# A change to a kernel

A Trainium2 kernel in Tile. Each change is traced through the code before it is run; then its result is given, and at the end why.

## The inputs

From the reference program:

~~~python
D_MODEL = 1024
BATCH = 1
SEQ = 512
DEPTH = 2
HEAD_DIM = 64
SB_HEADS = 6
RET_HEADS = 6
SB_WIDTH = SB_HEADS * HEAD_DIM
RET_WIDTH = RET_HEADS * HEAD_DIM
S5_WIDTH = D_MODEL - SB_WIDTH - RET_WIDTH
S5_GROUP_CH = 16
S5_GROUPS = S5_WIDTH // S5_GROUP_CH
S5_STATE = 64
D_MIX = SB_WIDTH + RET_WIDTH + S5_WIDTH
D_IN = 3 * SB_WIDTH + 4 * RET_WIDTH + S5_WIDTH
D_FF = ((8 * D_MODEL + 3 * 256 - 1) // (3 * 256)) * 256
CHUNK = 128
N_META = 16
PAD_FRONT = CHUNK - N_META
ROPE_BASE = 10000.0
RMS_EPS = 1e-6
kernel_name = "hymba_sb_retention_s5_hybrid"
_drawn_inputs = setup_inputs
def setup_inputs(seed: int = 0) -> dict:
    key = jax.random.key(seed)
    ks = jax.random.split(key, 24)
    f32 = jnp.float32
    def nrm(k, shape, scale):
        return scale * jax.random.normal(k, shape, f32)
    return {
        'x': nrm(ks[0], (BATCH, SEQ, D_MODEL), 1.0),
        'meta_tokens': nrm(ks[1], (N_META, D_MODEL), 1.0),
        'norm1_g': 1.0 + nrm(ks[2], (DEPTH, D_MODEL), 0.02),
        'w_in': nrm(ks[3], (DEPTH, D_MODEL, D_IN), D_MODEL ** -0.5),
        'sb_q_g': 1.0 + nrm(ks[4], (DEPTH, HEAD_DIM), 0.02),
        'sb_k_g': 1.0 + nrm(ks[5], (DEPTH, HEAD_DIM), 0.02),
        'ret_q_g': 1.0 + nrm(ks[6], (DEPTH, HEAD_DIM), 0.02),
        'ret_k_g': 1.0 + nrm(ks[7], (DEPTH, HEAD_DIM), 0.02),
        'ret_out_g': 1.0 + nrm(ks[8], (DEPTH, RET_WIDTH), 0.02),
        's5_lam_re': -0.5 + nrm(ks[9], (DEPTH, S5_GROUPS, S5_STATE), 0.01),
        's5_lam_im': math.pi * jnp.arange(S5_STATE, dtype=f32) + nrm(ks[10], (DEPTH, S5_GROUPS, S5_STATE), 0.01),
        's5_log_dt': jax.random.uniform(ks[11], (DEPTH, S5_GROUPS), f32, math.log(1e-3), math.log(1e-1)),
        's5_b_re': nrm(ks[12], (DEPTH, S5_GROUPS, S5_STATE, S5_GROUP_CH), (2 * S5_GROUP_CH) ** -0.5),
        's5_b_im': nrm(ks[13], (DEPTH, S5_GROUPS, S5_STATE, S5_GROUP_CH), (2 * S5_GROUP_CH) ** -0.5),
        's5_c_re': nrm(ks[14], (DEPTH, S5_GROUPS, S5_GROUP_CH, S5_STATE), (2 * S5_STATE) ** -0.5),
        's5_c_im': nrm(ks[15], (DEPTH, S5_GROUPS, S5_GROUP_CH, S5_STATE), (2 * S5_STATE) ** -0.5),
        's5_d': nrm(ks[16], (DEPTH, S5_WIDTH), 1.0),
        's5_w_glu': nrm(ks[17], (DEPTH, S5_WIDTH, S5_WIDTH), S5_WIDTH ** -0.5),
        'w_out': nrm(ks[18], (DEPTH, D_MIX, D_MODEL), D_MIX ** -0.5),
        'norm2_g': 1.0 + nrm(ks[19], (DEPTH, D_MODEL), 0.02),
        'w_gate': nrm(ks[20], (DEPTH, D_MODEL, D_FF), D_MODEL ** -0.5),
        'w_up': nrm(ks[21], (DEPTH, D_MODEL, D_FF), D_MODEL ** -0.5),
        'w_down': nrm(ks[22], (DEPTH, D_FF, D_MODEL), D_FF ** -0.5),
    }
def setup_inputs(seed=0):
    import zlib
    import numpy as np
    out = dict(_drawn_inputs(seed))
    spreads = {}
    factors = {'sb_q_g': 8.0,
     'sb_k_g': 8.0,
     'ret_q_g': 5.453,
     'ret_k_g': 5.286,
     'ret_out_g': 5.764,
     's5_lam_re': 64.0,
     's5_lam_im': 30.096,
     's5_log_dt': 31.4,
     's5_b_re': 43.872,
     's5_b_im': 43.472,
     's5_c_re': 42.568,
     's5_c_im': 42.696,
     'norm2_g': 2.967}
    for name, (base, spread) in spreads.items():
        noise = np.random.default_rng([zlib.crc32(name.encode()), seed]).standard_normal(out[name].shape)
        drawn = base * np.exp(spread * noise) if base else spread * noise
        out[name] = jnp.asarray(drawn.astype(out[name].dtype))
    for name, factor in factors.items():
        out[name] = (out[name] * factor).astype(out[name].dtype)
    return out
~~~

## The kernel

This version passes the check below. Parts that the changes do not touch are left out, as marked.

~~~python
import math
from contextlib import ExitStack
import concourse.bass as bass
import concourse.tile as tile
from concourse import mybir
from concourse._compat import with_exitstack
F32 = mybir.dt.float32
F32R = mybir.dt.float32r
BF16 = mybir.dt.bfloat16
AF = mybir.ActivationFunctionType
ALU = mybir.AluOpType
PSUM = bass.MemoryType.PSUM
P = 128
NM = 16
S = 512
T = NM + S
DM = 1024
KD = DM // P
DFF = 2816
NF = DFF // P
HALF = T // 2
NT_SLOTS = 60
AHEAD = 4
WLAG = 1000
LEAD = 200
HOP = 200
DMA = 3500
TICKS = 6
BANKS = 5
GROUPS = 7
HOLD = (2, 0)
WENG = (1, 1, 0)
EPS = 1e-6
Q = 4
NCH = T // Q
C_SQ, C_SK, C_SV, C_RQ, C_RK, C_RV, C_RG, C_U = 0, 384, 768, 1152, 1536, 1920, 2304, 2688
LAYERS = 2
OUT_PARTS = (((0, 1, 2), (6, 7), (3, 4, 5)), ((6, 7), (0, 1, 2), (3, 4, 5)))
FF_PARTS = (8, 8, 6)
KT0 = [0, 128, 256, 384, 400]
G_A = [(0, 0, 272, 0), (1, 128, 272, 272), (2, 256, 272, 416)]
G_B1 = [(0, 272, 528, 0), (1, 272, 528, 256)]
G_B2 = [(2, 272, 528, 0), (3, 384, 528, 256), (4, 512, 528, 400)]
def width(g):
    return g[-1][3] + g[-1][2] - g[-1][1]
PROJ = ("000111uu222333344445555", "uu000333311122244445555")
def proj_order(l):
    o, seen = [], {}
    for c in PROJ[l]:
        i = seen[c] = seen.get(c, -1) + 1
        if c == "u":
            o.append(("u", i))
        elif c in "012":
            o.append((("sq", "sk", "sv")[i], int(c)))
        else:
            o.append((("rq", "rk", "rv", "rg")[i], int(c) - 3))
    return o
def mlp_order():
    o, f0, late = [], 0, []
    for nf in FF_PARTS:
        for f in range(f0, f0 + nf):
            o += [("gate", f, f0, nf), ("up", f, f0, nf)]
            if f == f0:
                o += late
        late = [("down", m, f0, nf) for m in range(KD)]
        f0 += nf
    return o + late
COL = {"sq": C_SQ, "sk": C_SK, "sv": C_SV, "rq": C_RQ, "rk": C_RK, "rv": C_RV, "rg": C_RG, "u": C_U}
@with_exitstack
def hybrid_kernel(ctx, tc, A, out, dbg=None):
    nc = tc.nc
    busy = {"PE": 0.0, "V": 0.0, "SC": 0.0, "G": 0.0}
    now = [None]
    def spend(key, ns):
        t = now[0]
        start = max(busy[key], busy["PE"])
        if t:
            if key != t[3]:
                t[3], t[4] = key, t[1]
            start = max(start, t[4])
            t[1] = max(t[1], start + ns + HOP)
        busy[key] = start + ns
    class Timed:
        def __init__(self, eng, key, fixed, each):
            self.eng, self.key, self.fixed, self.each = eng, key, fixed, each
        def __getattr__(self, name):
            f = getattr(self.eng, name)
            def issue(*a, **k):
                o = k.get("out", a[0] if a else None)
                n = 1
                for d in o.shape[1:]:
                    n *= d
                spend(self.key, self.fixed + self.each * n)
                return f(*a, **k)
            return issue
    V = Timed(nc.vector, "V", 70, 1.05)
    SC = Timed(nc.scalar, "SC", 180, 0.7)
    G = Timed(nc.gpsimd, "G", 110, 2.1)
    def mm(out, lhsT, rhs, start, stop, more=False):
        n = out.shape[-1] / 2.4
        spend("PE", 2 * max(107.0, 2 * n) if rhs.dtype == F32 else max(107.0, n) + 3)
        nc.tensor.matmul(out, lhsT=lhsT, rhs=rhs, start=start, stop=stop, skip_group_check=more)
    class TE:
        @staticmethod
        def transpose(*a):
            spend("PE", 110)
            nc.tensor.transpose(*a)
    cp = ctx.enter_context(tc.tile_pool(name="cp", bufs=1))
    hp = ctx.enter_context(tc.tile_pool(name="hp", bufs=1))
    tp = ctx.enter_context(tc.tile_pool(name="tp", bufs=NT_SLOTS))
    gp = ctx.enter_context(tc.tile_pool(name="gp", bufs=6))
    vp = ctx.enter_context(tc.tile_pool(name="vp", bufs=2))
    wr = ctx.enter_context(tc.tile_pool(name="wr", bufs=2))
    wh = ctx.enter_context(tc.tile_pool(name="wh", bufs=3))
    wl = ctx.enter_context(tc.tile_pool(name="wl", bufs=3))
    mx = ctx.enter_context(tc.tile_pool(name="mx", bufs=8, space=PSUM))
    nc.scalar.preload_act_table_set("natural_log_exp_and_others")
    uid = [0]
    def nm(s):
        uid[0] += 1
        return f"{s}_{uid[0]}"
    def tt(s="t"):
        return tp.tile([P, T], F32, tag="t", name=nm(s))
    def bank(s="b"):
        return mx.tile([P, 512], F32, tag="mx", name=nm(s))
    tasks = []
    def spawn(gen, at=0.0):
        tasks.append([gen, at, None, None, 0.0])
    free = {"bank": BANKS, "group": GROUPS}
    def take(what, n):
        if free[what] < n:
            yield lambda: free[what] >= n
        free[what] -= n
    def banks(n):
        yield from take("bank", n)
    def freed(n, what="bank"):
        free[what] += n
    def tick(most=TICKS):
        done = 0
        for t in list(tasks):
            if done < most and t[1] <= busy["PE"] + LEAD and (t[2] is None or t[2]()):
                tasks.remove(t)
                now[0] = t
                t[3] = None
                try:
                    t[2] = next(t[0])
                    tasks.append(t)
                except StopIteration:
                    pass
                now[0] = None
                done += 1
        return done
    def drain(until=None):
        while tasks and not (until and until()):
            if not tick():
                later = [t[1] for t in tasks if t[2] is None or t[2]()]
                if not later:
                    raise RuntimeError("nothing can go on")
                busy["PE"] = max(busy["PE"], min(later) - LEAD)
    def R_(ap):
        return ap.bitcast(F32R)
    def dump(name, ap):
        if dbg is not None and name in dbg:
            nc.sync.dma_start(out=dbg[name], in_=ap)
    def const(shape, dt, name):
        return cp.tile(shape, dt, tag=name, name=name)
    ident = const([P, P], F32, "ident")
    G.memset(ident, 1.0)
    G.affine_select(out=ident, in_=ident, pattern=[[-1, P]], base=0, channel_multiplier=1,
                    compare_op=ALU.is_equal, fill=0.0)
    identb = const([P, P], BF16, "identb")
    V.tensor_copy(out=identb, in_=ident)
    masks = {}
    for name, g in (("A", G_A), ("B2", G_B2)):
        n = width(g)
        m = masks[n] = const([P, n], BF16, "mask" + name)
        G.memset(m, 0.0)
        for j, q0, q1, o0 in g:
            c = slice(o0, o0 + min(q1 - q0, P))
            G.affine_select(out=m[:, c], in_=m[:, c], pattern=[[1, c.stop - c.start]], base=q0 - KT0[j],
                            channel_multiplier=-1, compare_op=ALU.is_gt, fill=-1e30)
            if j == 4:
                G.affine_select(out=m[:, c], in_=m[:, c], pattern=[[0, c.stop - c.start]], base=KT0[4] - 4 * P,
                                channel_multiplier=1, compare_op=ALU.is_ge, fill=-1e30)
    keep = const([P, P], F32, "keep")
    G.memset(keep, 1.0)
    G.affine_select(out=keep, in_=keep, pattern=[[1, P]], base=0, channel_multiplier=-1,
                    compare_op=ALU.is_ge, fill=0.0)
    tri_f = tt("trif")
    G.memset(tri_f[:, :2 * P], -1.0)
    G.affine_select(out=tri_f[:, :P], in_=tri_f[:, :P], pattern=[[-1, P]], base=0, channel_multiplier=1,
                    compare_op=ALU.is_ge, fill=0.0)
    tri = const([P, P], F32R, "tri")
    V.tensor_copy(out=tri, in_=tri_f[:, :P])
    ones = const([P, P], F32R, "ones")
    V.tensor_copy(out=ones, in_=tri_f[:, P:2 * P])
    G.memset(tri_f[:, :P], 1.0 / DM)
    G.memset(tri_f[:, P:2 * P], 0.0)
    G.memset(tri_f[0:64, P:P + 64], 1.0 / 64)
    G.memset(tri_f[64:128, P + 64:2 * P], 1.0 / 64)
    meanw = const([P, P], F32R, "meanw")
    V.tensor_copy(out=meanw, in_=tri_f[:, :P])
    blk = const([P, P], F32, "blk")
    V.tensor_copy(out=blk, in_=tri_f[:, P:2 * P])
    bias = const([P, 2], F32, "bias")
    G.memset(bias[:, 0:1], EPS)
    G.memset(bias[:, 1:2], 1.0)
    epsb, oneb = bias[:, 0:1], bias[:, 1:2]
    cols = const([P, 98], F32, "cols")
    h = [hp.tile([P, T], F32, tag=f"h{k}", name=f"h{k}") for k in range(KD)]
    class Unit:
        def __init__(self, src, kt, c, lo_eng):
            self.src, self.kt, self.c, self.n, self.lo_eng = src, kt, c, kt * c, lo_eng
            self.r = wr.tile([P, 1024], F32, tag="wr", name=nm("wr"))
            self.a = self.b = None
        def load(self, i=0, pieces=1):
            k = slice(self.kt // pieces * i, self.kt // pieces * (i + 1))
            q = slice(self.c * k.start, self.c * k.stop)
            nc.sync.dma_start(out=self.r[:, q].rearrange("p (k c) -> p k c", c=self.c), in_=self.src[:, k, :])
            return q
        def split(self, q=None):
            if self.a is None:
                self.a = wh.tile([P, 1024], F32R, tag="wh", name=nm("wh"))
                self.b = wl.tile([P, 1024], F32R, tag="wl", name=nm("wl"))
            q = q or slice(0, self.n)
            r, a, b = self.r[:, q], self.a[:, q], self.b[:, q]
            SC.copy(out=a, in_=r)
            yield
            self.lo_eng.tensor_tensor(out=b, in0=r, in1=a.bitcast(F32), op=ALU.subtract)
        def start(self):
            self.parts = self.split()
            spawn(self.drive(), busy["PE"] + WLAG)
        def drive(self):
            yield
            for _ in self.parts:
                yield
        def use(self):
            for _ in self.parts:
                pass
            return tuple(t[:, :self.n].rearrange("p (k c) -> p k c", c=self.c) for t in (self.a, self.b))
    plan, units = [], []
    for l in range(LAYERS):
        for i, (n, p) in enumerate(proj_order(l)):
            plan.append((A["w_in"][l, COL[n] // P + p], KD, P, G if plan and WENG[i % len(WENG)] else V))
        for ks in OUT_PARTS[l]:
            for m in range(KD // 2):
                plan.append((A["w_out"][l, m, :, ks[0]:ks[0] + len(ks), :], len(ks), 2 * P, G if m % 2 else V))
        for kind, i, f0, nf in mlp_order():
            if kind == "down":
                plan.append((A["w_down"][l, i, :, f0:f0 + nf, :], nf, P, V))
            else:
                plan.append((A["w_gate" if kind == "gate" else "w_up"][l, i], KD, P, V))
    used, splits = [0], [0]
    def weight():
        i = used[0]
        used[0] += 1
        while len(units) < min(i + AHEAD, len(plan)):
            units.append(Unit(*plan[len(units)]))
            units[-1].load()
        while splits[0] < min(i + AHEAD - 1, len(plan)):
            units[splits[0]].start()
            splits[0] += 1
        w = units[i].use()
        units[i] = None
        return w
    def open_ps(nt, s="pj"):
        return [bank(s), bank(s)] if nt == T else [bank(s)]
    def spans(nt):
        return [(0, HALF), (HALF, HALF)] if nt == T else [(0, nt)]
    def mm3(ps, w, x, c0=0, nt=T, first=True, last=True, ticks=TICKS):
        a, b = w
        xh, xl = x
        kt = len(xh)
        for k in range(kt):
            for i, (wt, xt) in enumerate(((a, xh), (a, xl), (b, xh))):
                for p, (c, n) in zip(ps, spans(nt)):
                    mm(p[:, :n], lhsT=wt[:, k, :], rhs=xt[k][:, c0 + c:c0 + c + n],
                       start=first and k == 0 and i == 0, stop=last and k == kt - 1 and i == 2)
                tick(ticks)
    def split(src, n=T, lo_eng=None):
        a, b = tt("hi"), tt("lo")
        SC.copy(out=R_(a[:, :n]), in_=src[:, :n])
        (lo_eng or V).tensor_tensor(out=R_(b[:, :n]), in0=src[:, :n], in1=a[:, :n], op=ALU.subtract)
        return R_(a), R_(b)
    def slow_split(src, n=T, lo_eng=None):
        a, b = tt("hi"), tt("lo")
        SC.copy(out=R_(a[:, :n]), in_=src[:, :n])
        yield
        (lo_eng or V).tensor_tensor(out=R_(b[:, :n]), in0=src[:, :n], in1=a[:, :n], op=ALU.subtract)
        yield
        return R_(a), R_(b)
    def rs_from(ps, dst, c0, n):
        SC.activation(dst[:, c0:c0 + n], ps, AF.Ln, bias=epsb)
    def rs_exp(dst):
        SC.activation(dst, dst, AF.Exp, scale=-0.5)
    class Norm:
        def __init__(self, l, gcol):
            self.xh, self.xl = [], []
            self.rr, self.col = tt("R"), gcol + 8 * l
            self.acc = [tt("acc"), tt("acc")]
        def parts(self, k):
            a, b = tt("xh"), tt("xl")
            g = cols[:, self.col + k:self.col + k + 1]
            SC.activation(R_(a), h[k], AF.Copy, scale=g)
            V.scalar_tensor_tensor(out=R_(b), in0=h[k], scalar=g, in1=a, op0=ALU.mult, op1=ALU.subtract)
            self.xh.append(R_(a))
            self.xl.append(R_(b))
        def square(self, k):
            a, e = self.acc[k % 2], (G, V)[k % 2]
            if k < 2:
                SC.activation(a, h[k], AF.Square)
            else:
                s = tt("sq")
                SC.activation(s, h[k], AF.Square)
                e.tensor_tensor(out=a, in0=a, in1=s, op=ALU.add)
            if k == KD - 1:
                a, b = self.acc
                V.tensor_tensor(out=a, in0=a, in1=b, op=ALU.add)
                self.acc = split(a)
        def finish(self):
            a, b = self.acc
            for i in range(2):
                ps = bank("nps")
                c = slice(HALF * i, HALF * i + HALF)
                mm(ps[:, :HALF], lhsT=meanw, rhs=a[:, c], start=True, stop=False)
                mm(ps[:, :HALF], lhsT=meanw, rhs=b[:, c], start=False, stop=True)
                rs_from(ps[:, :HALF], self.rr, HALF * i, HALF)
            rs_exp(self.rr)
        @property
        def x(self):
            return self.xh, self.xl
    def headnorm(t, gcol):
        s = tt("hsq")
        SC.activation(s, t, AF.Square)
        yield
        yield from banks(2)
        pss = []
        for i in range(2):
            ps = bank("hps")
            mm(ps[:, :HALF], lhsT=blk, rhs=s[:, HALF * i:HALF * i + HALF], start=True, stop=True)
            pss.append(ps)
        yield
        for i, ps in enumerate(pss):
            rs_from(ps[:, :HALF], s, HALF * i, HALF)
        rs_exp(s)
        yield
        freed(2)
        V.scalar_tensor_tensor(out=t, in0=t, scalar=cols[:, gcol:gcol + 1], in1=s, op0=ALU.mult, op1=ALU.mult)
        yield
    def sigmoid(dst, src, scale):
        SC.activation(dst, src, AF.Exp, scale=-scale)
        SC.activation(dst, dst, AF.Ln, bias=oneb)
        SC.activation(dst, dst, AF.Exp, scale=-1.0)
    def s5_scalars():
        W = 16
        w = cp.tile([P, 13 * W], F32, tag="s5w", name="s5w")
        dt, x, th, kf, t1, t2, den, fr, fi, sn, cs, q2, pw = (w[:, W * i:W * i + W] for i in range(13))
        big = cp.tile([P, 25 * W], F32, tag="s5p", name="s5p")
        cu, su, mg, ar, ai = (big[:, 5 * W * i:5 * W * i + 5 * W] for i in range(5))
        e = V
        def mul(o, a, b):
            e.tensor_tensor(out=o, in0=a, in1=b, op=ALU.mult)
        def add(o, a, b):
            e.tensor_tensor(out=o, in0=a, in1=b, op=ALU.add)
        def sub(o, a, b):
            e.tensor_tensor(out=o, in0=a, in1=b, op=ALU.subtract)
        def aff(o, a, m, c):
            e.tensor_scalar(out=o, in0=a, scalar1=m, scalar2=c, op0=ALU.mult, op1=ALU.add)
# ... lines 369 to 374 left out
        MAGIC = 12582912.0
# ... lines 376 to 399 left out
        def cmul(o, a, b):
            mul(t1, m_(cu, a), m_(cu, b))
            mul(t2, m_(su, a), m_(su, b))
            sub(m_(cu, o), t1, t2)
            mul(t1, m_(cu, a), m_(su, b))
            mul(t2, m_(su, a), m_(cu, b))
            add(m_(su, o), t1, t2)
            mul(m_(mg, o), m_(mg, a), m_(mg, b))
# ... lines 408 to 415 left out
        V.reciprocal(out=den, in_=den)
# ... lines 417 to 427 left out
    def s5_params(l, engines, scal, par):
        def on(eng):
            return (lambda o, a, b, op=op: eng.tensor_tensor(out=o, in0=a, in1=b, op=op)
                    for op in (ALU.mult, ALU.add, ALU.subtract))
# ... lines 432 to 435 left out
        nc.sync.dma_start(out=braw[:, :512], in_=A["bc"][l])
        now[0][1] = max(now[0][1], busy["PE"]) + DMA
        yield
        def v3(a):
            return a.rearrange("p (t c) -> p t c", c=16)
        def bc(a):
            return a.rearrange("p (t o) -> p t o", o=1).to_broadcast([P, 8, 16])
        def powers(m0, n):
            return (t.rearrange("p (m l t) -> p l t m", l=LAYERS, t=8)[:, l, :, m0:m0 + n, None].to_broadcast([P, 8, n, 16])
                    for t in (ar, ai))
        def wide(a, n):
            return a[:, :, None, :].to_broadcast([P, 8, n, 16])
        def v4(a, n):
            return a[:, :P * n].rearrange("p (t m c) -> p t m c", m=n, c=16)
# ... lines 450 to 461 left out
        def inputs(ri):
# ... lines 463 to 466 left out
            for hf in range(2):
                G.memset(ws[hf], 0.0)
            mul(v4(x1, Q), wide(bbi if ri else bbr, Q), pr)
            mul(v4(x2, Q), wide(bbr if ri else bbi, Q), pi)
            yield
            for q in range(2):
                r = slice(64 * q, 64 * q + 64)
                for hf in range(2):
                    o = ws[hf][r, :512].rearrange("p (m c) -> p m c", c=32)[:, :, 16 * q:16 * q + 16]
                    a, b = (x[r, 256 * hf:256 * hf + 256].rearrange("p (m c) -> p m c", c=16) for x in (x1, x2))
                    (add if ri else sub)(o, a, b)
            yield
            for hf in range(2):
                yield from banks(1)
                ps = bank("wps")
                for t in range(4):
                    TE.transpose(ps[:, P * t:P * t + P], ws[hf][:, P * t:P * t + P], ident)
# ... lines 484 to 486 left out
                yield
                freed(1)
            over.append("inputs")
        def outputs():
            c_r, c_i = v3(braw[:, 2 * P:3 * P]), v3(braw[:, 3 * P:4 * P])
            for hf in range(2):
                for ri in range(2):
                    gg[ri, hf] = gp.tile([P, 640], F32, tag="g", name=nm("gg"))
                    G.memset(gg[ri, hf], 0.0)
            for ri in range(2):
                mul, add, sub = on(engines[ri])
                pr, pi = powers(0, 5)
                x1, x2 = (gp.tile([P, 640], F32, tag="g", name=nm("gx")) for _ in range(2))
                mul(v4(x1, 5), wide(c_r, 5), pi if ri else pr)
                mul(v4(x2, 5), wide(c_i, 5), pr if ri else pi)
                yield
                for q in range(2):
                    r = slice(64 * q, 64 * q + 64)
                    for hf in range(2):
                        o = gg[ri, hf][r, :].rearrange("p (m c) -> p m c", c=32)[:, :, 16 * q:16 * q + 16]
                        a, b = (x[r, 320 * hf:320 * hf + 320].rearrange("p (m c) -> p m c", c=16) for x in (x1, x2))
                        if ri:
                            V.scalar_tensor_tensor(out=o, in0=a, scalar=-1.0, in1=b, op0=ALU.mult, op1=ALU.subtract)
                        else:
                            sub(o, a, b)
                yield
# ... lines 513 to 520 left out
            for hf in range(2):
                yield from banks(1)
                ps = bank("kps")
                for t in range(4):
                    for ri in range(2):
                        mm(ps[0:32, P * t:P * t + P], lhsT=bbd[ri][:, 32 * (4 * hf + t):32 * (4 * hf + t) + 32],
                           rhs=gg[ri, hf][:, 160 * t:160 * t + P], start=ri == 0, stop=ri == 1)
                tz[hf] = tt("tz")
# ... lines 529 to 534 left out
                yield
                freed(1)
            over.append("outputs")
        def phasors(hf):
            eng = engines[hf]
# ... lines 540 to 544 left out
            st = cp.tile([P, 16], F32, tag=f"st{hf}", name=nm("st"))
            sr, si = st[:, 0:4], st[:, 4:8]
            ua, ub = st[:, 8:12], st[:, 12:16]
            eng.tensor_copy(out=sr, in_=m_(cu, 4)[:, 4 * hf:4 * hf + 4])
            eng.tensor_copy(out=si, in_=m_(su, 4)[:, 4 * hf:4 * hf + 4])
# ... lines 550 to 568 left out
            ph[hf] = (pr, pi)
            over.append("phasors")
        yield
        rho = cp.tile([P, 8], F32, tag="rho", name=nm("rho"))
# ... lines 573 to 575 left out
        yield lambda: len(over) == 5
        par.append((we, gg, tz, ph, rho))
    def s5_mix(l, u, par, ys):
        we, gg, tz, ph, rho = par
        n3 = lambda t: t.rearrange("p (t n) -> p t n", n=NCH)
        for hf in range(2):
            ut = u[hf]
            uc = tt("uc")
            for t in range(4):
                for j in range(Q):
                    (SC.copy if (t + j) % 2 else V.tensor_copy)(
                        out=n3(uc)[32 * (3 - j):32 * (3 - j) + 32, t, :],
                        in_=ut[32 * t:32 * t + 32, :].rearrange("p (n q) -> p n q", q=Q)[:, :, j])
# ... lines 589 to 591 left out
            for b in range(2):
                yield from banks(2)
                es = []
                for ri in range(2):
                    ps = bank("es")
                    for t in range(2):
                        mm(ps[:, NCH * t:NCH * t + NCH], lhsT=we[ri, hf][:, P * (2 * b + t):P * (2 * b + t) + P],
                           rhs=n3(uc)[:, 2 * b + t, :], start=True, stop=True)
                    es.append(ps)
                yield
                c = slice(HALF * b, HALF * b + HALF)
                er, ei = es[0][:, :HALF], es[1][:, :HALF]
                V.tensor_tensor(out=fr[:, c], in0=er, in1=pr[:, c], op=ALU.mult)
# ... lines 605 to 607 left out
                yield
                freed(2)
                G.tensor_tensor(out=fr[:, c], in0=fr[:, c], in1=y1[:, c], op=ALU.add)
                G.tensor_tensor(out=fi[:, c], in0=fi[:, c], in1=y2[:, c], op=ALU.subtract)
# ... lines 612 to 629 left out
            for b in range(2):
                yield from banks(1)
                ps = bank("yps")
                for t in range(2):
                    o, tq = NCH * t, 2 * b + t
                    mm(ps[:, o:o + NCH], lhsT=tz[hf][:, P * tq:P * tq + P], rhs=n3(uc)[:, tq, :], start=True, stop=False)
                    for ri, x in ((0, xr), (1, xi)):
                        mm(ps[:, o + 1:o + NCH], lhsT=gg[ri, hf][:, 160 * tq + 32:160 * tq + 160],
                           rhs=n3(x)[:, tq, 0:NCH - 1], start=False, stop=ri == 1)
                yield
                for t in range(2):
# ... lines 641 to 647 left out
                    yield
                freed(1)
            dump(f"ys{l}{hf}", y)
            y3 = tt("y3")
# ... lines 652 to 654 left out
            V.tensor_tensor(out=y3, in0=y3, in1=y, op=ALU.mult)
            V.tensor_scalar(out=y3, in0=y3, scalar1=-25.0, scalar2=None, op0=ALU.max)
            yield
            sigmoid(y3, y3, 2.0 * math.sqrt(2.0 / math.pi))
            yield
            V.tensor_tensor(out=y, in0=y, in1=y3, op=ALU.mult)
            ys.append(y)
            yield
    def s5_glu(l, ys, res):
# ... lines 664 to 668 left out
        for y in ys:
            x.append((yield from slow_split(y)))
        xh, xl = [a for a, _ in x], [b for _, b in x]
        for m in range(2):
            yield from banks(2)
            ps = open_ps(T)
            mm3(ps, tuple(a[:, :, P * m:P * m + P] for a in w), (xh, xl), ticks=0)
            yield
            g = tt("glu")
            for p, (c, n) in zip(ps, spans(T)):
                V.tensor_scalar(out=g[:, c:c + n], in0=p[:, :n], scalar1=-40.0, scalar2=None, op0=ALU.max)
            yield
            freed(2)
            sigmoid(g, g, 1.0)
            yield
            V.tensor_tensor(out=g, in0=g, in1=ys[m], op=ALU.mult)
            res.append(g)
            yield
    def sb_group(q, k, r, g, gi, place, hl, ws):
        n = width(g)
        yield from banks(1)
        zp = bank("z")
        m = masks.get(n)
        if m is not None:
            mm(zp[:, :n], lhsT=identb, rhs=m, start=True, stop=False)
        for j, q0, q1, o0 in g:
            mm(zp[:, o0:o0 + q1 - q0], lhsT=k[r, KT0[j]:KT0[j] + P], rhs=q[r, q0:q1],
               start=m is None and j == g[0][0], stop=j == g[-1][0], more=m is None)
        yield
        z = zp[:, :n]
# ... lines 699 to 703 left out
        s = tt("sp")
        V.scalar_tensor_tensor(out=s[:, :n], in0=z, scalar=0.0, in1=e[:, :n], op0=ALU.max, op1=ALU.add)
        yield
        hl[gi] = yield from slow_split(s, n, G)
        for part in range(2):
            mm(zp[:, :n], lhsT=tri, rhs=hl[gi][part][:, :n], start=False, stop=True, more=True)
        behind = [(j, q0, q1, o0, i) for j, q0, q1, o0 in g for i in place if i > j]
        if any(place[t[4]][0] not in hl for t in behind):
            yield lambda: all(place[t[4]][0] in hl for t in behind)
        for j, q0, q1, o0, i in behind:
            g1, o1, p0 = place[i]
            a = max(q0, p0)
            for part in range(2):
                mm(zp[:, o0 + a - q0:o0 + q1 - q0], lhsT=ones, rhs=hl[g1][part][:, o1 + a - p0:o1 + q1 - p0],
                   start=False, stop=True, more=True)
        yield
        SC.activation(e[:, :n], z, AF.Exp)
        yield
        freed(1)
        ws[gi] = yield from slow_split(e, n, G)
    def sb_head(q, k, v, hh, o):
        r = slice(64 * hh, 64 * hh + 64)
        def weights(groups):
            hl, ws = {}, {}
            place = {j: (gi, o0, q0) for gi, g in enumerate(groups) for j, q0, q1, o0 in g}
            for gi, g in enumerate(groups):
                spawn(sb_group(q, k, r, g, gi, place, hl, ws), now[0][1])
            return ws
        started = []
        sets = ((G_A,), (G_B2, G_B1))
        yield from take("group", len(sets[0]))
        started.append(weights(sets[0]))
        for groups in sets:
            ws = started[-1]
            if groups is sets[0]:
                yield from take("group", len(sets[1]))
                started.append(weights(sets[1]))
            yield lambda: len(ws) == len(groups)
            yield from banks(1)
            av = bank("av")
            todo = sorted(((gi, t) for gi, g in enumerate(groups) for t in g), key=lambda x: x[1][0])
            qa, qb = todo[0][1][1], todo[0][1][2]
            for n, (gi, (j, q0, q1, o0)) in enumerate(todo):
                for part in range(2):
                    mm(av[:, q0 - qa:q1 - qa], lhsT=v[:, j, hh, :], rhs=ws[gi][part][:, o0:o0 + q1 - q0],
                       start=n == 0 and part == 0, stop=n == len(todo) - 1 and part == 1)
            ws.clear()
            yield
            freed(len(groups), "group")
            lo = tt("avl")
            SC.copy(out=lo[0:64, :qb - qa], in_=av[64:128, :qb - qa])
            yield
            V.tensor_tensor(out=o[r, qa:qb], in0=lo[0:64, :qb - qa], in1=av[0:64, :qb - qa], op=ALU.add)
            yield
            freed(1)
    def vparts(vt):
        v = vp.tile([P, 1280], F32R, tag="v", name=nm("v"))
        v4 = v.rearrange("p (j h c) -> p j h c", h=2, c=P)
        for j0, nj in ((0, 4), (4, 1)):
            yield from banks(1)
            ps = bank("vps")
            for j in range(nj):
                TE.transpose(ps[:, P * j:P * j + P], vt[:, KT0[j0 + j]:KT0[j0 + j] + P], ident)
            yield
            pv = ps[:, :P * nj].rearrange("p (j h d) -> p j h d", h=2, d=64)
            for hh in range(2):
                SC.copy(out=v4[:, j0:j0 + nj, hh, 0:64], in_=pv[:, :, hh, :])
            yield
            for hh in range(2):
                V.tensor_tensor(out=v4[:, j0:j0 + nj, hh, 64:128], in0=pv[:, :, hh, :],
                                in1=v4[:, j0:j0 + nj, hh, 0:64].bitcast(F32), op=ALU.subtract)
            yield
            freed(1)
        return v4
    def rotate(t, p, which):
        c, s, sw, m1 = tt("rc"), tt("rs"), tt("rsw"), tt("rm")
        nc.sync.dma_start(out=c, in_=A["rope"][which, p, 0])
        nc.sync.dma_start(out=s, in_=A["rope"][which, p, 1])
        for b in range(4):
            nc.sync.dma_start(out=sw[32 * b:32 * b + 32, :], in_=t[32 * (b ^ 1):32 * (b ^ 1) + 32, :])
        now[0][1] += DMA
        G.tensor_tensor(out=m1, in0=t, in1=c, op=ALU.mult)
        yield
        V.tensor_tensor(out=sw, in0=sw, in1=s, op=ALU.mult)
        V.tensor_tensor(out=m1, in0=m1, in1=sw, op=ALU.add)
        yield
        return m1
    def ret_pair(l, p, q, k, vt, gate, res):
        v = gp.tile([P, 640], F32, tag="g", name=nm("rv"))
        kt = tt("kt")
        for src, dst in ((vt, v), (k, kt)):
            yield from banks(1)
            ps = bank("rtp")
            for j in range(4):
                TE.transpose(ps[:, P * j:P * j + P], src[:, P * j:P * j + P], ident)
            yield
            SC.copy(out=dst[:, :512], in_=ps)
            yield
            freed(1)
        yield from banks(1)
        ps = bank("rtp")
        TE.transpose(ps[:NM, :P], vt[:, 512:528], ident)
        yield
        SC.copy(out=v[:NM, 512:640], in_=ps[:NM, :P])
        yield
        freed(1)
        st = tt("st")
        G.memset(st, 0.0)
        yield from banks(1)
        ps = bank("kv")
        for j in range(4):
            mm(ps[:, P * j:P * j + P], lhsT=kt[:, P * j:P * j + P], rhs=v[:, P * j:P * j + P], start=True, stop=True)
        yield
        for hh in range(2):
            r, c = slice(64 * hh, 64 * hh + 64), 64 * hh
            SC.copy(out=st[r, c:c + 64], in_=ps[r, c:c + 64])
        yield
        for j in range(1, 4):
            for hh in range(2):
                r, c = slice(64 * hh, 64 * hh + 64), P * j + 64 * hh
                V.tensor_tensor(out=st[r, c:c + 64], in0=st[r, c - P:c - P + 64], in1=ps[r, c:c + 64], op=ALU.add)
        yield
        freed(1)
        scs = []
        for hh in range(2):
            r = slice(64 * hh, 64 * hh + 64)
            sc = tt("sc")
            yield from banks(2)
            ps, ps2 = bank("sc"), bank("sc")
            for j in range(4):
                mm(ps[:, P * j:P * j + P], lhsT=k[r, P * j:P * j + P], rhs=q[r, P * j:P * j + P], start=True, stop=True)
            mm(ps2[:NM, :NM], lhsT=k[r, 512:528], rhs=q[r, 512:528], start=True, stop=True)
            yield
            V.tensor_tensor(out=sc[:, :512].rearrange("p (j c) -> p j c", c=P), in0=ps.rearrange("p (j c) -> p j c", c=P),
                            in1=keep[:, None, :].to_broadcast([P, 4, P]), op=ALU.mult)
            V.tensor_tensor(out=sc[:NM, 512:528], in0=ps2[:NM, :NM], in1=keep[:NM, :NM], op=ALU.mult)
            scs.append(sc)
            yield
            freed(2)
        yield from banks(2)
        op, op2 = bank("ro"), bank("ro")
        for j in range(5):
            n = P if j < 4 else NM
            d = op[:, P * j:P * j + n] if j < 4 else op2[:, :n]
            for hh in range(2):
                r = slice(64 * hh, 64 * hh + 64)
                mm(d[r], lhsT=v[:n, P * j + 64 * hh:P * j + 64 * hh + 64], rhs=scs[hh][:n, P * j:P * j + n],
                   start=True, stop=j == 0)
            if j:
                mm(d, lhsT=st[:, P * (j - 1):P * j], rhs=q[:, P * j:P * j + n], start=False, stop=True)
            if j == 2:
                yield
        o = tt("o")
        SC.copy(out=o[:, :512], in_=op)
        SC.copy(out=o[:, 512:528], in_=op2[:, :NM])
        yield
        freed(2)
        yield from headnorm(o, 80 + 3 * l + p)
        yield lambda: gate() is not None
        rg = gate()
        s = tt("sg")
        V.tensor_scalar(out=s, in0=rg, scalar1=-40.0, scalar2=None, op0=ALU.max)
        yield
        sigmoid(s, s, 1.0)
        yield
        G.tensor_tensor(out=s, in0=s, in1=rg, op=ALU.mult)
        yield
        V.tensor_tensor(out=o, in0=o, in1=s, op=ALU.mult)
        dump(f"ro{l}{p}", o)
        yield
        res.append(o)
    def load_h(k):
        nc.sync.dma_start(out=h[k], in_=A["h0"][k])
        if k == 0:
            nc.sync.dma_start(out=cols, in_=A["cols"])
            u = Unit(*plan[0])
            u.parts = ()
            for i in range(4):
                for _ in u.split(u.load(i, 4)):
                    pass
            units.append(u)
        elif k == 4:
            u = Unit(*plan[1])
            u.load()
            u.parts = u.split()
            units.append(u)
            u.use()
            splits[0] = 2
    nrm = Norm(0, 48)
    for k in range(KD):
        load_h(k)
        nrm.parts(k)
    for i in (90, 96):
        G.tensor_scalar(out=cols[:, i:i + 2], in0=cols[:, i:i + 2], scalar1=0.125, scalar2=None, op0=ALU.mult)
    for k in range(KD):
        nrm.square(k)
    par = []
    def first_params():
        yield
        scal.extend(s5_scalars())
        yield
        yield from s5_params(0, (V, G), scal, par)
    scal = []
    spawn(first_params())
    for l in range(LAYERS):
        got = {}
        mix = [None] * 8
        def proj(n, p):
            w = weight()
            ps = open_ps(T)
            mm3(ps, w, nrm.x)
            return ps
        def scaled(n, ps):
            t = tt(n)
            for b, (c, m) in zip(ps, spans(T)):
                V.tensor_tensor(out=t[:, c:c + m], in0=b[:, :m], in1=nrm.rr[:, c:c + m], op=ALU.mult)
            return t
        def after(n, p, t, l=l, got=got):
            yield
            if n in ("sq", "sk"):
                yield from headnorm(t, (90 if n == "sq" else 92) + l)
            elif n in ("rq", "rk"):
                yield from headnorm(t, (94 if n == "rq" else 96) + l)
                t = yield from rotate(t, p, 0 if n == "rq" else 1)
            elif n == "sv":
                yield lambda: p < 2 or (("done", p - 2, 0) in got and ("done", p - 2, 1) in got)
                t = yield from vparts(t)
            got[n, p] = t
        def sb_lane(hh, l=l, got=got, mix=mix):
            for p in range(3):
                yield lambda: all((n, p) in got for n in ("sq", "sk", "sv"))
                if ("sbo", p) not in got:
                    got["sbo", p] = tt("sbo")
                yield from sb_head(got["sq", p], got["sk", p], got["sv", p], hh, got["sbo", p])
                got["done", p, hh] = True
                if ("done", p, 1 - hh) in got:
                    dump(f"sb{l}{p}", got["sbo", p])
                    mix[p] = yield from slow_split(got["sbo", p])
        def ret_lane(l=l, got=got, mix=mix):
            for p in range(3):
                yield lambda: all((n, p) in got for n in ("rq", "rk", "rv"))
                res = []
                yield from ret_pair(l, p, got["rq", p], got["rk", p], got["rv", p], lambda: got.get(("rg", p)), res)
                mix[3 + p] = yield from slow_split(res[0])
        def s5_lane(l=l, got=got, mix=mix, par=par):
            yield lambda: ("u", 1) in got and bool(par)
            ys, so = [], []
            yield from s5_mix(l, [got["u", 0], got["u", 1]], par[0], ys)
            yield from s5_glu(l, ys, so)
            dump(f"so{l}", so[0])
            for i in range(2):
                mix[6 + i] = yield from slow_split(so[i])
        spawn(s5_lane())
        spawn(sb_lane(0))
        spawn(sb_lane(1))
        spawn(ret_lane())
        held = []
        for i, (n, p) in enumerate(proj_order(l)):
            held.append((n, p, proj(n, p)))
            if i == HOLD[l]:
                nrm.finish()
            if i >= HOLD[l]:
                for n, p, ps in held:
                    spawn(after(n, p, scaled(n, ps)), busy["V"])
                held = []
        last = l == LAYERS - 1
        c0, nt = (NM, S) if last else (0, T)
        def into_h(m, ps):
            for p, (c, n) in zip(ps, spans(nt)):
                d = h[m][:, c0 + c:c0 + c + n]
                V.tensor_tensor(out=d, in0=d, in1=p[:, :n], op=ALU.add)
# ... lines 975 to 992 left out
        mh, ml, gate = {}, {}, None
        for n, (kind, i, f0, nf) in enumerate(mlp_order()):
            w = weight()
            ps = open_ps(nt)
# ... lines 997 to 1015 left out
            for t, ps in ((a, gate), (b, ps)):
                for p, (c, m) in zip(ps, spans(nt)):
                    V.tensor_tensor(out=t[:, c:c + m], in0=p[:, :m], in1=rr[:, c0 + c:c0 + c + m], op=ALU.mult)
            s = tt("si")[:, :nt]
# ... lines 1020 to 1028 left out
    for m in range(KD):
        nc.sync.dma_start(out=out[m], in_=h[m][:, NM:])
_INS = ['x', 'meta_tokens', 'norm1_g', 'w_in', 'sb_q_g', 'sb_k_g', 'ret_q_g', 'ret_k_g', 'ret_out_g',
        's5_lam_re', 's5_lam_im', 's5_log_dt', 's5_b_re', 's5_b_im', 's5_c_re', 's5_c_im', 's5_d', 's5_w_glu',
        'w_out', 'norm2_g', 'w_gate', 'w_up', 'w_down']
_OUTS = [((KD, P, S), 'float32')]
def rope_tables():
    import numpy as np
    pos = np.arange(T, dtype=np.float32)
    inv = (np.float32(10000.0) ** (-np.arange(32, dtype=np.float32) / np.float32(32))).astype(np.float32)
    ang = (pos[:, None] * inv[None, :]).astype(np.float32).astype(np.float64)
    cos, sin = np.cos(ang).astype(np.float32).T, np.sin(ang).astype(np.float32).T
    lg = np.log1p(-np.exp2(-5.0 - np.arange(6)))
    t = np.zeros((2, 3, 2, P, T), np.float32)
    for p in range(3):
        for hh in range(2):
            for w, sign in ((0, 1.0), (1, -1.0)):
                d = np.exp(sign * lg[2 * p + hh] * np.arange(T))
                for b in range(2):
                    r = slice(64 * hh + 32 * b, 64 * hh + 32 * b + 32)
                    t[w, p, 0, r] = cos * d
                    t[w, p, 1, r] = (sin if b else -sin) * d
    return t
def layout(inputs):
# ... lines 1053 to 1055 left out
    L = LAYERS
    def blocks(w, m=P):
        l, r, n = w.shape
        return c(w.reshape(l, r // P, P, n // m, m).transpose(0, 3, 2, 1, 4))
    def states(x):
        return x.reshape(2, 8, 2, 64, 16).transpose(0, 2, 3, 1, 4).reshape(2, P, P)
    rows = [np.repeat(a["s5_log_dt"].reshape(16, 2), 64, axis=1), a["s5_lam_re"].reshape(16, P), a["s5_lam_im"].reshape(16, P),
            a["norm1_g"].reshape(16, P), a["norm2_g"].reshape(16, P), a["ret_out_g"].reshape(6, P), a["s5_d"].reshape(4, P)]
    rows += [np.tile(a[n], (1, 2)) for n in ("sb_q_g", "sb_k_g", "ret_q_g", "ret_k_g")]
# ... lines 1065 to 1074 left out
def kernel(**inputs):
# ... lines 1076 to 1079 left out
    from concourse.bass_utils import run_bass_kernel_spmd as _run
    nc = _bacc.Bacc("TRN2", target_bir_lowering=False, num_devices=1)
    arrays, args = {}, {}
    for name, a in layout(inputs).items():
        arrays[f"in_{name}_dram"] = a
        args[name] = nc.dram_tensor(f"in_{name}_dram", a.shape, _mybir.dt.from_np(a.dtype), kind="ExternalInput").ap()
    outs = []
    for i, (shape, dtype) in enumerate(_OUTS):
        dt = _mybir.dt.from_np(_np.dtype(dtype))
        outs.append(nc.dram_tensor(f"out_{i}_dram", shape, dt, kind="ExternalOutput").ap())
    with _tile.TileContext(nc, schedule_with_timeline_sim=True) as tc:
        hybrid_kernel(tc, args, outs[0])
    r = _run(nc, [arrays], core_ids=[0])
    return unlay(r.results[0]["out_0_dram"])
def unlay(o):
    import numpy as np
    return np.ascontiguousarray(np.asarray(o).reshape(DM, S).T)[None]
~~~

## The check

Each version is built for the chip and then run in the instruction-level simulator with its race detector on. The run must end, and the outputs must be finite and agree with the reference within bounds. A version can fail by a data race, a semaphore race, a deadlock, NaN or inf, wrong values, a read of memory that it has not written, or a refusal by the build. The simulator fills memory that was never written with NaN and refuses most reads of bytes that still belong to an earlier tile. Tile gives a tile its slot at its first write; tiles of one tag take their slots in the order in which the code first writes them, while other ready work may be reordered; a deadlock over slots is found when the kernel is built. The race detector takes semaphore waits and drains, with what follows from them, as order. Queue order serves between TensorE's matmuls and transposes, except in the row-tile case below; on another engine it does not order a compute instruction's write after an earlier compute instruction's read, whatever the distance. It also counts as data races, when nothing orders them, two engines on one PSUM bank and 32-partition quadrant, reads included; two matmuls from different row tiles of one tiling mode into one bank and quadrant; and two Pool instructions in which different Q7 cores both read or both write the same 16 partitions, the cores being counted from each operand's start partition. A wait on an engine's compute instruction covers its earlier compute instructions. Most reads of SBUF or PSUM bytes last written under another tensor's name are refused, padding included.

## Change 1, to the kernel above

~~~diff
--- before.py
+++ after.py
@@ -98,7 +98,8 @@
     G = Timed(nc.gpsimd, "G", 110, 2.1)
     def mm(out, lhsT, rhs, start, stop, more=False):
         n = out.shape[-1] / 2.4
-        spend("PE", 2 * max(107.0, 2 * n) if rhs.dtype == F32 else max(107.0, n) + 3)
+        t = 2 * max(107.0, 2 * n) if rhs.dtype == F32 else max(107.0, n) + 3
+        spend("PE", t / 2 if 64 in (rhs.shape[0], out.shape[0]) else t)
         nc.tensor.matmul(out, lhsT=lhsT, rhs=rhs, start=start, stop=stop, skip_group_check=more)
     class TE:
         @staticmethod
@@ -824,35 +825,39 @@
                 V.tensor_tensor(out=st[r, c:c + 64], in0=st[r, c - P:c - P + 64], in1=ps[r, c:c + 64], op=ALU.add)
         yield
         freed(1)
-        scs = []
-        for hh in range(2):
-            r = slice(64 * hh, 64 * hh + 64)
-            sc = tt("sc")
-            yield from banks(2)
-            ps, ps2 = bank("sc"), bank("sc")
-            for j in range(4):
-                mm(ps[:, P * j:P * j + P], lhsT=k[r, P * j:P * j + P], rhs=q[r, P * j:P * j + P], start=True, stop=True)
-            mm(ps2[:NM, :NM], lhsT=k[r, 512:528], rhs=q[r, 512:528], start=True, stop=True)
-            yield
+        scs = [tt("sc"), tt("sc")]
+        yield from banks(3)
+        pss, ps2 = [bank("sc"), bank("sc")], bank("sc")
+        def score(hh, j):
+            r, n = slice(64 * hh, 64 * hh + 64), P if j < 4 else NM
+            c = slice(P * j, P * j + n)
+            mm(pss[hh][:, c] if j < 4 else ps2[:n, :n], lhsT=k[r, c], rhs=q[r, c], start=True, stop=True)
+        def kept_last(sc):
+            V.tensor_tensor(out=sc[:NM, 512:528], in0=ps2[:NM, :NM], in1=keep[:NM, :NM], op=ALU.mult)
+        score(0, 4)
+        for j in range(4):
+            for hh in range(2):
+                score(hh, j)
+        yield
+        kept_last(scs[0])
+        for sc, ps in zip(scs, pss):
             V.tensor_tensor(out=sc[:, :512].rearrange("p (j c) -> p j c", c=P), in0=ps.rearrange("p (j c) -> p j c", c=P),
                             in1=keep[:, None, :].to_broadcast([P, 4, P]), op=ALU.mult)
-            V.tensor_tensor(out=sc[:NM, 512:528], in0=ps2[:NM, :NM], in1=keep[:NM, :NM], op=ALU.mult)
-            scs.append(sc)
-            yield
-            freed(2)
+        score(1, 4)
+        yield
+        kept_last(scs[1])
+        yield
+        freed(3)
         yield from banks(2)
         op, op2 = bank("ro"), bank("ro")
-        for j in range(5):
-            n = P if j < 4 else NM
-            d = op[:, P * j:P * j + n] if j < 4 else op2[:, :n]
+        tiles = [(j, P if j < 4 else NM, op[:, P * j:P * j + P] if j < 4 else op2[:, :NM]) for j in range(5)]
+        for j, n, d in tiles:
             for hh in range(2):
-                r = slice(64 * hh, 64 * hh + 64)
-                mm(d[r], lhsT=v[:n, P * j + 64 * hh:P * j + 64 * hh + 64], rhs=scs[hh][:n, P * j:P * j + n],
-                   start=True, stop=j == 0)
-            if j:
-                mm(d, lhsT=st[:, P * (j - 1):P * j], rhs=q[:, P * j:P * j + n], start=False, stop=True)
-            if j == 2:
-                yield
+                mm(d[64 * hh:64 * hh + 64], lhsT=v[:n, P * j + 64 * hh:P * j + 64 * hh + 64],
+                   rhs=scs[hh][:n, P * j:P * j + n], start=j in (0, 4), stop=True, more=True)
+        yield
+        for j, n, d in tiles[1:]:
+            mm(d, lhsT=st[:, P * (j - 1):P * j], rhs=q[:, P * j:P * j + n], start=False, stop=True, more=True)
         o = tt("o")
         SC.copy(out=o[:, :512], in_=op)
         SC.copy(out=o[:, 512:528], in_=op2[:, :NM])
~~~

### Trace

1. The diff, hunk by hunk.
 - `mm`: the Python cost handed to `spend("PE", ...)` is halved when 64 is the partition count of `rhs` or `out`. The emitted matmul is unchanged, but task interleaving shifts.
 - Scores: both `sc` tiles (tag "t") are made up front. `banks(3)` covers `pss[0]`, `pss[1]` and one shared `ps2` (tag "mx"). Loops become j outer, hh inner. `score(1, 4)` moves after the first vector reads; `freed(3)` closes.
 - Outputs: ten score-times-v matmuls come first into `op`/`op2`, with `start=j in (0, 4)`, `stop=True`, `more=True`. After a yield come four state matmuls with `start=False`.

2. Cost hunk. `rhs.shape[0]` and `out.shape[0]` are integers on every call: masks tiles, `xt[k][:, ...]` slices, `q[r, q0:q1]`. For a 128-column fp32 score, `t` = 2·max(107, 106.7) = 214 and the charge is 107. Only the times in `busy` and the ready times in `tick` move. Data dependences come from the emitted accesses, so the price alone cannot unorder two accesses. What it can move is how many tiles are live at once; step 8 takes that up.

3. Could interleaved scores put two row tiles into one bank? `k[r, c]` with hh=0 starts at partition 0, with hh=1 at 64, K=64: two row tiles that may run concurrently. j=0: `score(0,0)` writes `pss[0][:, 0:128]`, `score(1,0)` writes `pss[1][:, 0:128]`. j=2: columns 256:384 in the same two tiles. j=3: 384:512. Each tile is 512 fp32 = 2 KiB, one whole bank, and live tiles do not share a bank. Within `pss[0]` every writer is row tile 0; within `pss[1]` every writer is row tile 64. No collision there. Each uses `start=True`, clearing only bits; earlier finished columns keep their data, as the Trainium skill states for `first_mm`.

4. The shared `ps2` is the sharper case: `score(0, 4)` writes `ps2[:16,:16]` from row tile 0, and `score(1, 4)` writes the same bytes from row tile 64. Queue order would not serve between these. Between them stands `kept_last(scs[0])`, a VectorE read of `ps2[:NM, :NM]`, emitted before `score(1, 4)`. It needs a semaphore wait on `score(0, 4)` (read after write), and `score(1, 4)` needs one on that VectorE instruction (write after read). The chain PE → V → PE orders the two row tiles and the bank use. The second read, `kept_last(scs[1])`, follows `score(1, 4)` by read after write. Values: `scs[0]` receives head 0's block before it is overwritten, `scs[1]` head 1's. This suspicion closes on `kept_last(scs[0])`.

5. Does PE waiting on V make a cycle? Of this block's PE work, V's `kept_last(scs[0])` needs only `score(0, 4)`, emitted earlier on PE; it also needs `keep` and its `scs[0]` slot. The two 512-column multiplies need the eight scores, also earlier. Nothing that V needs is behind `score(1, 4)`. No cycle arises in this block itself. Operands are legal: VectorE takes one PSUM input with the SBUF `keep`, output in SBUF.

6. Written bits in `op`. j=0, hh=0, `start=True`, output partitions 0:64: clears the bank's bits in quadrants 0 and 1, writes columns 0:128. hh=1 does the same for quadrants 2 and 3. j=1, hh=0, `start=False`: bits of columns 128:256 are clear, so the product overwrites and sets them; hh=1 likewise on 64:128. j=2 and j=3 write columns 256:384 and 384:512 the same way. No later `start=True` touches `op`. In `op2`, j=4, hh=0 and hh=1 each start in their own two quadrants, columns 0:16. Then state j=1 adds on 128:256 with all four quadrants' bits set; j=3 adds on 384:512; j=4 adds in `op2[:, :16]`. Column block 0 gets no state term, as before. Had j=1 kept stale bits, old data would be summed; the two j=0 starts rule that out provided they run first. All are TensorE accesses to one bank, and queue order serves between them here.

7. Row tiles again, in `op`: for j<4, `v[:n]` is K=128, M=64, all rows used, so the two hh differ only in column tile, which the Trainium skill allows in one bank on disjoint partitions. In `op2`, K=16 starts at row 0 for both heads, same row tile; the state matmul then uses K=128, the full array rather than another row tile of one mode. `stop=True` has no effect on hardware by the Trainium skill, and `more=True` passes `skip_group_check`, covering both the early stops and later additions. Reads: `sc[:n, P*j:P*j+n]` is 128×128 for j<4 and 16×16 at 512:528, exactly the written regions. `SC.copy` of `op` and `op2[:, :NM]` reads columns fully written over 128 partitions, after the state matmuls by data dependence. Both heads' j=4 scores and masks precede those matmuls.

8. Bank accounting and slots. `take` admits 3 of `BANKS` = 5; holding nothing while waiting, this lane adds no hold-and-wait. `freed(3)` comes after the last read of `ps2` and of both `pss` is emitted, and every yield between is unconditional. Physical banks: 5 by tasks, 2 by `open_ps` in steady projection, 7 of 8. Could three never be free? Other lanes are finite and return their banks, so starvation delays rather than stops it. A delayed lane keeps `rq`, `rk`, `rv`, `rg` in tag "t" longer, and the new prices reshuffle other lanes over `NT_SLOTS` = 60. Peak for this lane is still two `sc` tiles, with `scs[1]` first written slightly earlier. Whether the peak over all lanes passes 60 rests on interleavings through partly omitted `s5_mix`, `phasors` and `sb_group`; no printed line shows an overrun. This stays a residual risk of a slot deadlock.

9. Weighing. The riskiest new access is `score(1, 4)` into the `ps2` bank that row tile 0 wrote, closed by `kept_last(scs[0])` between. The dropped `start=True` on j=1..3 is sound because j=0 cleared both quadrant pairs over the whole bank. No fault follows from the printed lines; only slot pressure from shifted timing remains possible. The forecast is a pass.

Verdict before the run: it passes the check (chance of passing: 80 in 100).

### Result

The version passed the check. It also gave the right result on a Trainium2 chip.

## Why change 1 passed

A near version failed with a data race:

~~~text
PsumBankConflict: PSUM bank conflict (core 0): PE WRITE(sc_341_2278) and the earlier PE WRITE(sc_341_2278) both use PSUM bank 3, partitions 0-31, and nothing orders them: the earlier instruction is PE instruction #1091 and engine PE is only synchronized with PE instructions through #1056. PSUM collision: two Tensor Engine matmuls from different row tiles (stationary operands at SBUF partitions 0 and 64, tiling mode 64x32) write the same PSUM bank quadrant (partitions 0-15 and 0-15) without ordering. The PE array runs different row tiles of one tiling mode concurrently; on trn2 this is NRT error 1004 (PSUM_COLLISION) at 4 or more fp32 columns per matmul and silently wrong sums at 1-2 columns. [cut]
~~~

From that version to this one:

~~~diff
--- before.py
+++ after.py
@@ -99,5 +99,6 @@
     def mm(out, lhsT, rhs, start, stop, more=False):
         n = out.shape[-1] / 2.4
-        spend("PE", 2 * max(107.0, 2 * n) if rhs.dtype == F32 else max(107.0, n) + 3)
+        t = 2 * max(107.0, 2 * n) if rhs.dtype == F32 else max(107.0, n) + 3
+        spend("PE", t / 2 if 64 in (rhs.shape[0], out.shape[0]) else t)
         nc.tensor.matmul(out, lhsT=lhsT, rhs=rhs, start=start, stop=stop, skip_group_check=more)
     class TE:
@@ -831,15 +832,19 @@
             r, n = slice(64 * hh, 64 * hh + 64), P if j < 4 else NM
             c = slice(P * j, P * j + n)
-            mm(pss[hh][:, c] if j < 4 else ps2[:n, 64 * hh:64 * hh + n], lhsT=k[r, c], rhs=q[r, c], start=True, stop=True)
+            mm(pss[hh][:, c] if j < 4 else ps2[:n, :n], lhsT=k[r, c], rhs=q[r, c], start=True, stop=True)
+        def kept_last(sc):
+            V.tensor_tensor(out=sc[:NM, 512:528], in0=ps2[:NM, :NM], in1=keep[:NM, :NM], op=ALU.mult)
         score(0, 4)
         for j in range(4):
             for hh in range(2):
                 score(hh, j)
+        yield
+        kept_last(scs[0])
+        for sc, ps in zip(scs, pss):
+            V.tensor_tensor(out=sc[:, :512].rearrange("p (j c) -> p j c", c=P), in0=ps.rearrange("p (j c) -> p j c", c=P),
+                            in1=keep[:, None, :].to_broadcast([P, 4, P]), op=ALU.mult)
         score(1, 4)
         yield
-        for hh, sc in enumerate(scs):
-            V.tensor_tensor(out=sc[:, :512].rearrange("p (j c) -> p j c", c=P), in0=pss[hh].rearrange("p (j c) -> p j c", c=P),
-                            in1=keep[:, None, :].to_broadcast([P, 4, P]), op=ALU.mult)
-            V.tensor_tensor(out=sc[:NM, 512:528], in0=ps2[:NM, 64 * hh:64 * hh + NM], in1=keep[:NM, :NM], op=ALU.mult)
+        kept_last(scs[1])
         yield
         freed(3)
~~~

The place most likely to break is the bank of `ps2`. `score(0, 4)` writes `ps2[:n, :n]` with a stationary operand starting at partition 0, and `score(1, 4)` writes the same 16 partitions with one starting at partition 64: two row tiles in one bank and quadrant. The rule comes from the check and the message, and the Trainium skill's PSUM page agrees: TensorE queue order does not serve across row tiles of one tiling mode in one bank and quadrant.

The line that keeps it right is `kept_last(scs[0])`, emitted between the two scores. Its VectorE read of `ps2[:NM, :NM]` waits for `score(0, 4)`, and `score(1, 4)`, which overwrites those bytes, waits for that read. PE to V to PE is the order.

The near version wrote `ps2[:n, 64 * hh:64 * hh + n]`, so the heads had disjoint columns, and read both blocks only after `score(1, 4)`. The message reports that outcome: two PE writes to one `sc` tile, stationary operands at partitions 0 and 64, partitions 0-15 of each, synchronized only through #1056 while the earlier write is #1091. These are the two j=4 scores: no other printed matmul writes 16 partitions of a bank named `sc`.

The 128-column scores stay apart because `pss[0]` and `pss[1]` are separate banks, one row tile each.

The trace in hindsight. Step 4 decided it: the read between the two `ps2` writes, closed on `kept_last(scs[0])`, is what separates this version from the failing one. Step 3 closes the banks of `pss`, and step 6 the bits in `op`, where j=0 starts clear both pairs of quadrants.

Step 7 stands: in `op2` the K=16 operands of both heads start at row 0, and the state matmul uses all 128 rows, so two row tiles of one mode do not meet there. 

Step 8's slot doubt rested partly on left-out lines; the pass settles it for this build.

To carry over. When matmuls of one tiling mode whose stationary operands start at different partitions share a PSUM bank and quadrant, look for something between the two writes that orders them: a wait, a drain or, as here, a read by another engine that overlaps both; disjoint columns of the bank do not order them.
